# A change to a kernel

A Trainium2 kernel in raw Bass. Each change is traced through the code before it is run; then its result is given, and at the end why.

## The inputs

From the reference program:

~~~python
D_MODEL = 1024
BATCH = 1
SEQ = 256
DEPTH = 1
MIX_WIDTH = D_MODEL
FNET_WIDTH = MIX_WIDTH // 2
FNET_GROUPS = 4
FNET_GROUP_DIM = FNET_WIDTH // FNET_GROUPS
HEAD_DIM = 64
N_Q_HEADS = (MIX_WIDTH - FNET_WIDTH) // HEAD_DIM
N_KV_HEADS = 2
GQA_GROUP = N_Q_HEADS // N_KV_HEADS
ATTN_WIDTH = N_Q_HEADS * HEAD_DIM
KV_WIDTH = N_KV_HEADS * HEAD_DIM
IN_WIDTH = FNET_WIDTH + ATTN_WIDTH + 2 * KV_WIDTH
D_FF = 2752
GRID_W = 64
AXIS_DIM = HEAD_DIM // 2
ROPE_THETA = 10000.0
Q_BLOCK = 128
EPS = 1e-6
DEPTH_2 = 2
N_A = DEPTH_2 // 2
N_B = DEPTH_2 - N_A
CONV_W = 3
N_HEADS = 8
HEAD_DIM_2 = D_MODEL // N_HEADS
BLOCK = 256
TOPK = 3
Q_CHUNK = 32
ROT_DIM = HEAD_DIM_2 // 4
ROPE_THETA_2 = 500000.0
MEM_LEN = 256
MEM_HEADS = 4
MEM_HEAD_DIM = D_MODEL // MEM_HEADS
D_FF_2 = ((8 * D_MODEL + 3 * 256 - 1) // (3 * 256)) * 256
_drawn_inputs = setup_inputs
def setup_inputs(seed=0):
    out = dict(first_inputs(seed))
    for name, value in second_inputs(seed + 1).items():
        if name != "x":
            out[name + "_2"] = value
    return out
def setup_inputs(seed=0):
    import zlib
    import numpy as np
    out = dict(_drawn_inputs(seed))
    spreads = {}
    factors = {'fnet_b': 2.73,
     'q_norm': 8.0,
     'k_norm': 8.0,
     'norm_mem_2': 8.0,
     'norm_memkv_2': 8.0,
     'norm_ffn_2': 3.566,
     'norm_final_2': 2.799,
     'kv_norm_2': 8.0}
    for name, (base, spread) in spreads.items():
        noise = np.random.default_rng([zlib.crc32(name.encode()), seed]).standard_normal(out[name].shape)
        drawn = base * np.exp(spread * noise) if base else spread * noise
        out[name] = __import__('jax').numpy.asarray(drawn.astype(out[name].dtype))
    for name, factor in factors.items():
        out[name] = (out[name] * factor).astype(out[name].dtype)
    return out
~~~

## The kernel

This version passes the check below. Parts that the changes do not touch are left out, as marked.

~~~python
from contextlib import ExitStack
import numpy as np
import concourse.bass as bass
from concourse import mybir
F32 = mybir.dt.float32
F32R = mybir.dt.float32r
I32 = mybir.dt.int32
ALU = mybir.AluOpType
ACT = mybir.ActivationFunctionType
AX = mybir.AxisListType
P = 128
S = 256
D = 1024
KB = D // P
KP = KB // 2
NT = S // P
TILE = 16
RING = 3
FF = 22
PEEL = 4
EPS = 1e-6
# ... lines 22 to 29 stand in the diff
    ("gu0", FF), ("down0", FF // 2), ("w_in", 5), ("gqa", len(GQA)), ("w_out", KP),
    ("gu1", FF), ("down1", FF // 2), ("conv_in", 12), ("conv_out", KP),
    ("mem0", len(MEM0)), ("mem_o0", KP), ("gu2", FF), ("down2", FF // 2),
# ... lines 33 to 37 left out
FIRST, COUNT, ROT = {}, {}, {}
_t = _r = 0
for _name, _n in STREAM:
    FIRST[_name], COUNT[_name], ROT[_name] = _t, _n, _r
# ... lines 42 to 54 stand in the diff
           ("fnet_b", 4), ("q_norm", 1), ("k_norm", 1)]
CONSTS = [("rotate", P), ("head_ones", 2), ("ident", P), ("axial_cos", S), ("axial_sin", S), ("causal", P), ("inv_freq", 1)]
FOURIER = [("dft_feature", 2 * P), ("dft_cos", NT * S), ("dft_sin", NT * S)]
def columns(table):
    at, out = 0, {}
# ... lines 60 to 66 left out
SUMS = ["x0", "mem", "mix", "ffn2", "mix0", "mem0", "ffn0", "mix1", "mem1", "ffn1", "final"]
SUM = {n: i for i, n in enumerate(SUMS)}
# ... lines 69 to 75 left out
SCALE = {"gqa": GQ_DIM ** -0.5, "mem0": MEM_DIM ** -0.5, "moba": MOBA_DIM ** -0.5, "mem1": MEM_DIM ** -0.5}
# ... lines 77 to 85 left out
def program(nc, weights, x_t, mem_t, vectors, consts, fourier, fnet_w, positions, out_t):
    ctx = ExitStack()
    with ctx:
# ... lines 89 to 96 left out
        mem = sb("mem", [P, KB, S])
        work = sb("work", [P, KB, S])
# ... lines 99 to 102 left out
        h_hi = sb("h_hi", [P, FF, S], F32R)
        h_lo = sb("h_lo", [P, FF, S], F32R)
        q_t = sb("q_t", [P, KB, S])
        k_t = sb("k_t", [P, KB, S])
# ... lines 107 to 112 left out
        m_cos = sb("m_cos", [32, S])
        m_sin = sb("m_sin", [32, S])
        pos = m_cos[:].bitcast(I32)
        r_x = sb("r_x", [P, S])
# ... lines 117 to 126 left out
        probs = [scratch[:, 2 * i:2 * i + 2, :] for i in range(2)]
        probs_t = [scratch[:, 4 + 2 * i:6 + 2 * i, :] for i in range(2)]
        conv_s = [scratch[:, 0:2, :], scratch[:, 2:4, :]]
        tap_s = scratch[:, 4:6, :]
        gv_t, gk_t, f_w = q_t[:, 4, :], q_t[:, 5, :], q_t[:, 6:8, :].rearrange("p a (b d) -> p (a b) d", d=P)
        dft_feature = v_s[:, 0, 2 * P:4 * P]
        dft_cos = v_s[:, 0, 512:1024].rearrange("p (t s) -> p t s", t=NT)
        dft_sin = v_s[:, 1, 512:1024].rearrange("p (t s) -> p t s", t=NT)
        bank = [ctx.enter_context(nc.psum_tensor(f"bank{i}", [P, 2, S], F32)) for i in range(8)]
        rot = bank[0:3]
        stat_bank = bank[3]
        acc = bank[4:8]
        def v(name, i=0):
            if name == "gain2":
                return gain2[:, i:i + 1]
            a = VCOL[name][0] + i
            return vec[:, a:a + 1]
        def c(name):
            a, b = CCOL[name]
            return con[:, a:b]
        def both(t, n=2, rows=P):
            return t.rearrange("p (o s) -> p o s", o=1).to_broadcast([rows, n, S])
        def rows_of(tile, k0, k1):
            return tile.rearrange("p (m k) c -> p m k c", m=2)[:, :, k0:k1, :]
        def pair(b):
            return slice(2 * b, 2 * b + 2)
# ... lines 153 to 156 left out
        vec_landed, mem_landed, const_landed = sem("vec_landed"), sem("mem_landed"), sem("const_landed")
# ... lines 158 to 161 left out
        drained = sem("drained")
# ... lines 163 to 167 left out
        factor, spread, spread_read = sem("factor"), sem("spread"), sem("spread_read")
        linked = sem("linked")
        trig_ready, trig_done = sem("trig_ready"), sem("trig_done")
        qk_squared, qk_sum, qk_root, qk_spread, qk_normed, qk_rotated, qk_done = (
            sem(n) for n in ("qk_squared", "qk_sum", "qk_root", "qk_spread", "qk_normed", "qk_rotated", "qk_done"))
        v_turned, v_copied = sem("v_turned"), sem("v_copied")
        f_feat, f_feat_copied, f_seq, f_seq_copied, f_out, f_rounded, f_split = (
            sem(n) for n in ("f_feat", "f_feat_copied", "f_seq", "f_seq_copied", "f_out", "f_rounded", "f_split"))
# ... lines 176 to 179 left out
        rope_rotated, rope_done = sem("rope_rotated"), sem("rope_done")
# ... lines 181 to 187 stand in the diff
                if kind == "gqa":
# ... lines 189 to 195 left out
                else:
                    parts = PARTS[kind]
                    units.append(dict(q=[q_t[:, 2 * n + i, :] for i in range(2)],
                                      k=[k_t[:, 2 * n + i, :] for i in range(2)],
                                      v=[v_s[:, :, (2 * n + i) * P:(2 * n + i + 1) * P] for i in range(2)],
                                      rows=slice(0, P), blocks=(2 * n, 2 * n + 2), causal=False,
# ... lines 202 to 207 stand in the diff
            for b in range(KP):
                sp.dma_start(rows_of(raw[0][:], 2 * b, 2 * b + 2), rows_of(weights[0], 2 * b, 2 * b + 2)).then_inc(start_landed[b], 16)
            for i in range(2):
                a, b = i * KB // 2, (i + 1) * KB // 2
# ... lines 212 to 223 stand in the diff
                sp.dma_start(dst, fourier[:, a:b]).then_inc(fourier_landed, 16)
            sp.dma_start(f_w, fnet_w).then_inc(fourier_landed, 16)
            with sp.Fori(4, TILES // RING) as i:
                for s in range(RING):
                    sp.wait_ge(weight_lo, RING * i + s - RING + 1)
                    sp.dma_start(raw[s][:], weights[RING * i + s]).then_inc(landed[s], 16)
# ... lines 230 to 237 left out
        def _(pool):
# ... lines 239 to 241 left out
            for i, name in enumerate(FOLDED):
                for b in range(1, KP):
                    pool.wait_ge(squared, KP * SUM[name] + b + 1)
                    if b > 1:
                        pool.wait_ge(folded, (KP - 1) * i + b - 1)
                    pool.tensor_tensor(work[:, 0:2, :], work[:, 0:2, :], work[:, pair(b), :], ALU.add).then_inc(folded, 1)
        @block.tensor
        def _(pe):
            def products(out, hi, lo, rhs_hi, rhs_lo, first, last):
# ... lines 251 to 257 stand in the diff
                for k in range(*ks):
# ... lines 259 to 276 stand in the diff
                                      wh[:, k], wl[:, k], k == 0 and n == 0, k == KB - 1)
                if ks[1] == KB:
# ... lines 279 to 287 stand in the diff
                pe.wait_ge(ones_set, 2)
                if SUM[name]:
                    pe.wait_ge(spread_read, SUM[name])
                blocks, cols = (2, 1) if name in FOLD else (KB, 2) if name == "mix0" else (KB, 1)
                if name in FOLD:
                    pe.wait_ge(folded, (KP - 1) * (FOLD[name] + 1))
                for k in range(blocks):
                    if name not in FOLD and k % 2 == 0:
                        pe.wait_ge(squared, KP * SUM[name] + k // 2 + 1)
                    for n in range(NT):
                        mm = pe.matmul(stat_bank[:, 0, cols * n:cols * (n + 1)], work[:, k, n * P:(n + 1) * P],
                                       weigh[:, k, 0:cols], start=k == 0 and n == 0, stop=k == blocks - 1,
                                       skip_group_check=True)
                mm.then_inc(summed, 1)
            def spread_diagonal(count, half):
                pe.wait_ge(factor, count)
                for t in range(NT):
                    mm = pe.matmul(stat_bank[:, half, t * P:(t + 1) * P], ones[:], diag[:, t, :], start=True, stop=True)
# ... lines 306 to 324 stand in the diff
                        square_tile(3 * i + (t0 + PEEL + q), rot[(r0 + PEEL + q) % 3], xn_hi, xn_lo,
                                    slot=(t0 + PEEL + q) % RING)
            def down(n, early=None, late=None):
                t0 = FIRST[f"down{n}"]
# ... lines 329 to 351 left out
                pe.wait_ge(weight_lo, t0 + FF // 2)
                pe.wait_ge(h_split, FF * n + FF)
                blocks((t0 + FF // 2 - 1) % RING, FF - 2, [(k, m) for m in range(KB) for k in range(2)], False, True)
            def residual(name, ready):
# ... lines 356 to 374 stand in the diff
                        pe.wait_ge(a_exp, u - 1)
# ... lines 376 to 382 stand in the diff
                        keys = (t + 1) * P if a["causal"] else S
                        for i, (q, k) in enumerate(zip(a["q"], a["k"])):
                            mm = pe.matmul(acc[u % 2][:, t, 0:keys], q[:, t * P:(t + 1) * P], k[:, 0:keys],
                                           start=i == 0, stop=i == len(a["q"]) - 1)
# ... lines 387 to 398 stand in the diff
                    for t in range(NT):
                        for kt in range(t + 1 if a["causal"] else NT):
                            mm = pe.transpose(acc[2][:, kt, t * P:(t + 1) * P], probs[u % 2][:, t, kt * P:(kt + 1) * P],
                                              c("ident"))
# ... lines 403 to 408 stand in the diff
                    if u:
                        pe.wait_ge(a_split, u)
                    for i, val in enumerate(a["v"]):
                        for kt in range(NT):
                            q0 = kt * P if a["causal"] else 0
                            mm = pe.matmul(acc[3][:, i, q0:S], val[:, kt, :], probs_t[u % 2][:, kt, q0:S],
# ... lines 415 to 421 left out
            def head_sums():
                pe.wait_ge(qk_squared, 3)
                for t in range(NT):
                    for b in range(GQ_HEADS // 2):
                        at = GQ_HEADS * t + 2 * b
                        mm = pe.matmul(stat_bank[:, 0, at:at + 2], qk_sq[b][:, t * P:(t + 1) * P], c("head_ones"),
                                       start=True, stop=True)
# ... lines 429 to 437 stand in the diff
            def feature_sums(g):
                pe.wait_ge(drained, ROT["w_in"] + 5)
# ... lines 440 to 446 stand in the diff
            pe.wait_ge(qk_root, 1)
            for h in range(GQ_HEADS):
                b, rows = h // 2, slice(h % 2 * GQ_DIM, (h % 2 + 1) * GQ_DIM)
                for t in range(NT):
                    at = GQ_HEADS * t + h
                    mm = pe.matmul(acc[(b + 1) // 2][rows, (b + 1) % 2, t * P:(t + 1) * P],
                                   root[:, 1, at:at + 1].to_broadcast([P, GQ_DIM]), c("ident"), start=True, stop=True)
                if h in (1, 5, 9):
                    mm.then_inc(qk_spread, 1)
            for g in range(4):
                f_s = probs[g % 2]
                pe.wait_ge(f_feat_copied, g + 1)
# ... lines 459 to 466 stand in the diff
                    pe.wait_ge(qk_normed, g + 1)
                    if g:
# ... lines 469 to 479 stand in the diff
            gate_up(1, "ffn2")
# ... lines 481 to 521 stand in the diff
            down(3)
            sums("final")
            spread_factor("final")
        @block.scalar
        def _(act):
# ... lines 527 to 529 left out
            def split(t, slot=None, turn=None):
                if slot is None:
                    if t >= TILES:
                        return
                    slot, turn = t % RING, t // RING
                act.wait_ge(landed[slot], 16 * (turn if slot < 2 else turn + 1))
                if not isinstance(t, int) or t >= RING:
                    act.wait_ge(tile_done, t - (RING - 1))
                act.activation(w_hi[slot][:], raw[slot][:], ACT.Copy).then_inc(weight_hi, 1)
            def after(t):
                split(t + RING)
# ... lines 541 to 546 left out
            def squares(name, src):
                if SUM[name]:
                    act.wait_ge(summed, SUM[name])
                for b in range(KP):
                    square_pair(b, src)
# ... lines 552 to 558 left out
            def gate_up(n):
                t0, r0 = FIRST[f"gu{n}"], ROT[f"gu{n}"]
                def tile(t, j, buf, slot, turn):
                    split(t + RING, slot, turn)
                    act.wait_ge(drained, j + (r0 + 1))
                    act.activation(gu_s[buf][:, 0, :], gu_s[buf][:, 0, :], ACT.Silu).then_inc(gated, 1)
                    act.wait_ge(whole, j + (FF * n + 1))
# ... lines 566 to 571 stand in the diff
                        tile(3 * i + t, 3 * i + (PEEL + q), (PEEL + q) % 3, t % RING, i + (t // RING + 1))
            def down_splits(n):
                t0 = FIRST[f"down{n}"]
# ... lines 575 to 578 left out
            def attention(kind):
                u0, units, scale = UNIT0[kind], plan(kind), SCALE[kind]
                def exponentials(n):
                    u, a = u0 + n, units[n]
                    act.wait_ge(a_max, u + 1)
                    if u >= 2:
                        act.wait_ge(a_turned, u - 1)
                    for t in range(NT):
                        keys = (t + 1) * P if a["causal"] else S
                        e = act.activation(probs[u % 2][:, t, 0:keys], acc[u % 2][:, t, 0:keys], ACT.Exp, scale=scale,
# ... lines 589 to 599 stand in the diff
                        act.wait_ge(a_out, u - 1)
                    if a["causal"]:
                        act.activation(probs_t[u % 2][:, 0, :], acc[2][:, 0, :], ACT.Copy)
# ... lines 603 to 608 stand in the diff
            def start(i, tile, k0, k1, last):
                act.wait_ge(start_landed[i], 16)
                act.activation(rows_of(w_hi[tile][:], k0, k1), rows_of(raw[tile][:], k0, k1),
                               ACT.Copy).then_inc(weight_hi if last else start_hi, 1)
# ... lines 613 to 619 left out
# ... lines 620 to 627 stand in the diff
            act.wait_ge(trig_ready, 1)
            act.activation(m_sin[:], scratch[0:32, 6, :], ACT.Sin).then_inc(trig_done, 1)
# ... lines 630 to 644 stand in the diff
            for g in range(4):
# ... lines 646 to 659 stand in the diff
# ... lines 660 to 703 left out
        def _(dve):
            links = [0]
            def link(e):
                links[0] += 1
                e.then_inc(linked, 1)
                dve.wait_ge(linked, links[0])
            def split(t, slot=None):
                if slot is None:
                    if t >= TILES:
                        return
                    slot = t % RING
                dve.wait_ge(weight_hi, t + 1)
                dve.tensor_tensor(w_lo[slot][:], raw[slot][:], w_hi[slot][:].bitcast(F32), ALU.subtract).then_inc(weight_lo, 1)
            def after(t):
                split(t + RING - 1)
# ... lines 719 to 759 left out
            def spread_to(name, r):
                dve.wait_ge(spread, SUM[name] + (2 if SUM[name] > SUM["mix0"] else 1))
                dve.tensor_copy(r[:], stat_bank[:, 1, :]).then_inc(spread_read, 1)
                dve.wait_ge(spread_read, SUM[name] + 1)
            def gate_up(n, name):
                t0, r0 = FIRST[f"gu{n}"], ROT[f"gu{n}"]
                def scaled(t, buf, block_of):
                    dve.wait_ge(tile_done, t + 1)
                    dve.tensor_tensor(gu_s[buf], rot[block_of][:], both(r_x[:]), ALU.mult).then_inc(drained, 1)
# ... lines 769 to 771 left out
# ... lines 772 to 785 stand in the diff
# ... lines 786 to 800 left out
            def part(kind, j):
                what, i = PARTS[kind][j]
                t, src = FIRST[kind] + j, rot[(ROT[kind] + j) % 3]
                of_memory = kind != "moba" and what != "q"
                dve.wait_ge(tile_done, t + 1)
                if what == "v":
                    col = col_m if of_memory else col_x
                    for n in range(NT):
                        e = dve.tensor_scalar(v_s[:, n, 2 * P * i:2 * P * (i + 1)], src[:, n, :], col[:, n:n + 1], None, ALU.mult)
                else:
# ... lines 811 to 818 stand in the diff
                    top, low = small[:, u % 2, 0, :], small[:, u % 2, 1, :]
                    dve.wait_ge(a_scores, u + 1)
                    if a["causal"]:
                        own = [acc[u % 2][:, t, t * P:(t + 1) * P] for t in range(NT)]
                        dve.tensor_tensor(own[0], own[0], c("causal"), ALU.add)
                        link(dve.tensor_tensor(own[1], own[1], c("causal"), ALU.add))
                        for t in range(NT):
                            e = dve.tensor_reduce(top[:, t:t + 1], acc[u % 2][:, t, 0:(t + 1) * P], AX.X, ALU.max)
                        link(e)
                    else:
                        link(dve.tensor_reduce(top, acc[u % 2][:], AX.X, ALU.max))
                    dve.tensor_scalar(low, top, -scale, None, ALU.mult).then_inc(a_max, 1)
                def normalise(n):
                    u, a = u0 + n, units[n]
                    dve.wait_ge(a_exp, u + 1)
                    link(dve.reciprocal(small[:, u % 2, 3, :], small[:, u % 2, 2, :]))
                    for t in range(NT):
                        keys = (t + 1) * P if a["causal"] else S
                        pr = probs[u % 2][:, t, 0:keys]
                        e = dve.tensor_scalar(pr, pr, small[:, u % 2, 3, t:t + 1], None, ALU.mult)
                    e.then_inc(a_probs, 1)
                def rest(n):
                    u, a = u0 + n, units[n]
                    b0, b1 = a["blocks"]
# ... lines 843 to 859 stand in the diff
# ... lines 860 to 867 left out
# ... lines 868 to 875 stand in the diff
            dve.wait_ge(mem_landed, 16)
            factors("mem", col_m)
# ... lines 878 to 894 left out
            def qkf(j):
                src = rot[(ROT["w_in"] + j) % 3]
                dve.wait_ge(tile_done, FIRST["w_in"] + j + 1)
                if j == 0:
                    dve.tensor_tensor(gk_t, src[:, 0, :], r_x[:], ALU.mult)
                    e = dve.tensor_tensor(gv_t, src[:, 1, :], r_x[:], ALU.mult)
                else:
# ... lines 902 to 915 stand in the diff
            after(FIRST["w_in"] + 3)
            def head_norm_rope(g):
                n = 1 if g == 0 else 2
                part_t = q_t[:, 5:6, :] if g == 0 else q_t[:, 2 * g - 2:2 * g, :]
                inv = acc[0][:, 1:2, :] if g == 0 else acc[g][:]
                dve.wait_ge(qk_spread, g + 1)
                dve.scalar_tensor_tensor(part_t, part_t, v("q_norm" if g else "k_norm"), inv, ALU.mult, ALU.mult).then_inc(qk_normed, 1)
# ... lines 923 to 925 left out
                link(dve.tensor_tensor(tmp, stat_bank[:, 0:n, :], both(c("axial_sin"), n), ALU.mult))
                dve.tensor_tensor(part_t, part_t, tmp, ALU.add).then_inc(qk_done, 1)
            for g in range(4):
# ... lines 929 to 937 stand in the diff
# ... lines 938 to 942 left out
            dve.wait_ge(summed, SUM["mix0"] + 1)
# ... lines 944 to 956 left out
            for p in range(KP):
# ... lines 958 to 978 left out
                dve.tensor_tensor(h_lo[:, pair(p), :], tap_s, h_hi[:, pair(p), :].bitcast(F32), ALU.subtract).then_inc(y_split, 1)
                if p == 0:
                    dve.wait_ge(spread, SUM["mix0"] + 2)
                    for k in range(KB):
                        e = dve.scalar_tensor_tensor(x[:, k, :], x[:, k, :], v("final_norm", k), stat_bank[:, 0, :], ALU.mult, ALU.mult)
                    e.then_inc(spread_read, 1)
            stream("conv_out", "norm_mem0", "mem0")
# ... lines 986 to 995 stand in the diff
# ... lines 996 to 1001 left out
            stream("down2", "kv_norm", "kv")
# ... lines 1003 to 1027 stand in the diff
            stream("mem_o1", "norm_ffn1", "ffn1")
# ... lines 1029 to 1047 left out
    both = [np.pad(a, ((0, 0), (0, pad))).reshape(D, FF, 1, P) for a in (gate, up)]
    return column_blocks(np.concatenate(both, axis=2).reshape(D, 2 * FF * P))
# ... lines 1050 to 1061 left out
    rotate = np.zeros((P, P))
# ... lines 1063 to 1074 left out
        dft_feature=np.concatenate([cf, sf], 1), dft_cos=by_tile(cs * ortho), dft_sin=by_tile(-ss * ortho), rotate=rotate,
# ... lines 1076 to 1085 left out
    w_in = np.concatenate([k, val, q[:, head_cols], f], axis=1)
# ... lines 1087 to 1109 left out
    for kind, parts in PARTS.items():
# ... lines 1111 to 1136 left out
~~~

## The check

Each version is built for the chip and then run in the instruction-level simulator with its race detector on. The run must end, and the outputs must be finite and agree with the reference within bounds. A version can fail by a data race, a semaphore race, a deadlock, NaN or inf, wrong values, a read of memory that it has not written, or a refusal by the build. The simulator fills memory that was never written with NaN and refuses most reads of bytes that still belong to an earlier tile.

## Change 1, to the kernel above

~~~diff
--- before.py
+++ after.py
@@ -22,8 +22,8 @@
 GQ_DIM, MEM_DIM, MOBA_DIM = 64, 256, 128
 GQ_HEADS = 10
 MEM0 = [("v", 0), ("q", 0), ("q", 1), ("q", 2), ("q", 3), ("v", 1), ("v", 2), ("v", 3)]
-MOBA = [(m, j) for m in "kqv" for j in range(KP)]
-MEM1 = [("k", 0), ("q", 0), ("k", 1), ("q", 1), ("k", 2), ("q", 2), ("v", 0), ("k", 3), ("q", 3), ("v", 1), ("v", 2), ("v", 3)]
+MOBA = [("k", 0), ("k", 1), ("q", 0), ("q", 1), ("v", 0), ("k", 2), ("q", 2), ("v", 1), ("k", 3), ("q", 3), ("v", 2), ("v", 3)]
+MEM1 = [("k", 0), ("k", 1), ("q", 0), ("q", 1), ("v", 0), ("k", 2), ("q", 2), ("k", 3), ("q", 3), ("v", 1), ("v", 2), ("v", 3)]
 GQA = [("k", j) for j in range(KP)]
 PARTS = {"gqa": GQA, "mem0": MEM0, "moba": MOBA, "mem1": MEM1}
 STREAM = [
@@ -42,13 +42,21 @@
     _t += _n
     _r += 0 if _name in WRITE else _n
 TILES = _t
-AHEAD = {"gqa": 0, "mem0": 4, "moba": 8, "mem1": 4}
-BETWEEN = {
-    "gqa": {0: [0], 2: [1], 4: [2], 6: [3]},
-    "mem0": {0: [4], 1: [5], 2: [6], 3: [7]},
-    "moba": {0: [8], 2: [9], 4: [10], 6: [11]},
-    "mem1": {0: [4, 5, 6], 1: [7, 8, 9], 2: [10], 3: [11]},
+AHEAD = {"gqa": 1, "mem0": 4, "moba": 5, "mem1": 5}
+PIECES = {
+    "gqa": {0: ([(1, 0, 3)], [(1, 3, 6)]), 1: ([], [(1, 6, 8), (2, 0, 1)]), 2: ([], [(2, 1, 4)]), 3: ([], [(2, 4, 7)]),
+            4: ([], [(2, 7, 8), (3, 0, 2)]), 5: ([], [(3, 2, 4)]), 6: ([], [(3, 4, 6)]), 7: ([], [(3, 6, 8)])},
+    "mem0": {0: ([(4, 0, 4)], [(4, 4, 8), (5, 0, 4)]), 1: ([], [(5, 4, 8), (6, 0, 4)]), 2: ([], [(6, 4, 8), (7, 0, 5)]),
+             3: ([(7, 5, 8)], [])},
+    "moba": {0: ([(5, 0, 4)], [(5, 4, 8), (6, 0, 6)]),
+             1: ([], [("k", 2), (6, 6, 8), (7, 0, 4), ("q", 2), (7, 4, 6)]),
+             2: ([], [(7, 6, 8), (8, 0, 8)]),
+             3: ([], [(9, 0, 2), ("k", 3), (9, 2, 8), (10, 0, 2), ("q", 3), (10, 2, 4)]),
+             4: ([], [(10, 4, 8), (11, 0, 2)]), 5: ([], [(11, 2, 5)]), 6: ([(11, 5, 8)], [])},
+    "mem1": {0: ([(5, 0, 8), (6, 0, 8), (7, 0, 2)], [(7, 2, 8), (8, 0, 8)]), 1: ([], [(9, 0, 8), (10, 0, 3)]),
+             2: ([], [(10, 3, 8), (11, 0, 4)]), 3: ([(11, 4, 8)], [])},
 }
+ROPES = [("k", 0), ("k", 1), ("q", 0), ("q", 1), ("k", 2), ("q", 2), ("k", 3), ("q", 3)]
 VECTORS = [("ffn1_norm", KB), ("mix_norm", KB), ("ffn2_norm", KB), ("final_norm", KB), ("norm_mix0", KB),
            ("norm_mix1", KB), ("norm_mem0", KB), ("norm_mem1", KB), ("norm_memkv0", KB), ("norm_memkv1", KB),
            ("norm_ffn0", KB), ("norm_ffn1", KB), ("norm_final", KB), ("kv_norm", KB), ("conv_w", 3 * KB),
@@ -181,7 +189,6 @@
         out_ready, stored = sem("out_ready"), sem("stored")
         CONST_DMAS = 2 * 16
         FOURIER_DMAS = 4 * 16
-        ROPE = {"k": 0, "q": KP}
         def plan(kind):
             units = []
             for n in range(UNITS[kind]):
@@ -202,6 +209,8 @@
                                       qk_tile=max(parts.index(p) for p in (("q", n), ("k", n)) if p in parts),
                                       v_tile=parts.index(("v", n))))
             return units
+        def ended(kind, n, i):
+            return [piece[0] for piece in PIECES[kind].get(n, ([], []))[i] if piece[-1] == KB]
         block = ctx.enter_context(nc.Block())
         @block.sync
         def _(sp):
@@ -212,12 +221,12 @@
                 sp.dma_start(rows_of(raw[1][:], a, b), rows_of(weights[1], a, b)).then_inc(start_landed[KP + i], 16)
             sp.dma_start(raw[2][:], weights[2]).then_inc(landed[2], 16)
             sp.dma_start(con[:], consts).then_inc(const_landed, 16)
+            sp.dma_start(mem[:], mem_t).then_inc(mem_landed, 16)
             sp.dma_start(pos, positions).then_inc(const_landed, 16)
             with sp.Fori(1, 4) as i:
                 for s in range(RING):
                     sp.wait_ge(weight_lo, RING * i + s - RING + 1)
                     sp.dma_start(raw[s][:], weights[RING * i + s]).then_inc(landed[s], 16)
-            sp.dma_start(mem[:], mem_t).then_inc(mem_landed, 16)
             for name, dst in (("dft_feature", v_s[:, 0, 256:512]), ("dft_cos", v_s[:, 0, 512:1024]),
                               ("dft_sin", v_s[:, 1, 512:1024])):
                 a, b = FCOL[name]
@@ -251,7 +260,7 @@
                 pe.matmul(out, hi, rhs_hi, start=first, stop=False, skip_group_check=True)
                 pe.matmul(out, hi, rhs_lo, start=False, stop=False, skip_group_check=True)
                 return pe.matmul(out, lo, rhs_hi, start=False, stop=last, skip_group_check=True)
-            def square_tile(t, out, a_hi, a_lo, slot=None, ready=None, midway=None, in_parts=False, ks=(0, KB)):
+            def square_tile(t, out, a_hi, a_lo, slot=None, ready=None, beside={}, in_parts=False, ks=(0, KB)):
                 slot = t % RING if slot is None else slot
                 if ks[0] == 0 and not in_parts:
                     pe.wait_ge(weight_lo, t + 1)
@@ -259,18 +268,20 @@
                     if ready is not None:
                         for s, value in ready(k):
                             pe.wait_ge(s, value)
-                    if midway is not None and k == KB - 3:
-                        midway()
+                    if k in beside:
+                        beside[k]()
                     for m in range(2):
                         mm = products(out[:, m, :], w_hi[slot][:, m * KB + k, :], w_lo[slot][:, m * KB + k, :],
                                       a_hi[:, k, :], a_lo[:, k, :], k == 0 and m == 0, k == KB - 1)
                 if ks[1] == KB:
                     mm.then_inc(tile_done, 1)
-            def value_tile(t, out, a_hi, a_lo, ks=(0, KB)):
+            def value_tile(t, out, a_hi, a_lo, beside={}, ks=(0, KB)):
                 wh, wl = (w[t % RING][:].rearrange("p (m k) c -> p k m c", m=2) for w in (w_hi, w_lo))
                 if ks[0] == 0:
                     pe.wait_ge(weight_lo, t + 1)
                 for k in range(*ks):
+                    if k in beside:
+                        beside[k]()
                     for n in range(NT):
                         o = out[:, n, :].rearrange("p (m c) -> p m c", m=2)
                         mm = products(o, a_hi[:, k, n * P:(n + 1) * P], a_lo[:, k, n * P:(n + 1) * P],
@@ -279,9 +290,9 @@
                     mm.then_inc(tile_done, 1)
             def operand(name):
                 return lambda k: [(split_done, KP * OPERAND[name] + k // 2 + 1)] if k % 2 == 0 else []
-            def rotating(name, j):
+            def rotating(name, j, fresh=True):
                 r = ROT[name] + j
-                if r >= 3:
+                if r >= 3 and fresh:
                     pe.wait_ge(drained, r - 2)
                 return rot[r % 3]
             def sums(name):
@@ -306,19 +317,18 @@
                 mm.then_inc(spread, 1)
             def spread_factor(name):
                 spread_diagonal(SUM[name] + (2 if SUM[name] > SUM["mix0"] else 1), 1)
+            def norm(name):
+                return {1: {3: lambda: sums(name)}, 2: {2: lambda: spread_factor(name)}}
             def gate_up(n, name):
                 phase = f"gu{n}"
                 t0, r0 = FIRST[phase], ROT[phase]
-                at = 1 if n == 0 else 0
                 for j in range(PEEL):
                     ready = operand(name) if j == 0 else None
                     if n == 0 and j < 2:
                         ready = ((lambda k: operand(name)(k) + ([(start_lo, k // 2 + 1)] if k in (0, 2, 4) else [(weight_lo, 1)] if k == 6 else []))
                                  if j == 0 else (lambda k: [(start_lo, KP)] if k == 0 else [(weight_lo, 2)] if k == KB // 2 else []))
                     square_tile(t0 + j, rotating(phase, j), xn_hi, xn_lo, ready=ready, in_parts=n == 0 and j < 2,
-                                midway=(lambda: spread_factor(name)) if j == at + 1 else None)
-                    if j == at:
-                        sums(name)
+                                beside=norm(name).get(j, {}))
                 with pe.Fori(0, (FF - PEEL) // 3) as i:
                     for q in range(3):
                         pe.wait_ge(drained, 3 * i + (r0 + PEEL + q - 2))
@@ -356,19 +366,34 @@
                 pe.wait_ge(written, KP * WRITE[name])
                 for b in range(KP):
                     square_tile(FIRST[name] + b, acc[b], h_hi, h_lo, ready=ready if b == 0 else None)
-            def part(kind, j, **more):
+            def part(kind, j, ks=(0, KB), **more):
                 what = PARTS[kind][j][0]
-                t, out = FIRST[kind] + j, rotating(kind, j)
+                t, out = FIRST[kind] + j, rotating(kind, j, ks[0] == 0)
                 if kind == "moba":
                     src = (h_hi[:, KB:2 * KB, :], h_lo[:, KB:2 * KB, :]) if what == "q" else (xn_hi, xn_lo)
                 else:
                     src = (xn_hi, xn_lo) if what == "q" else (mn_hi, mn_lo)
                 if what == "v":
-                    value_tile(t, out, *src)
+                    value_tile(t, out, *src, ks=ks, beside=more.get("beside", {}))
                 else:
-                    square_tile(t, out, *src, **more)
-            def attention(kind, after_first=None):
+                    square_tile(t, out, *src, ks=ks, **more)
+            def rotate_group(what, j):
+                g, part_t = ROPES.index((what, j)), k_t if what == "k" else q_t
+                pe.wait_ge(drained, ROT["moba"] + MOBA.index((what, j)) + 1)
+                if g:
+                    pe.wait_ge(rope_done, g)
+                else:
+                    pe.wait_ge(spread_read, SUM["mix1"] + 1)
+                pe.matmul(stat_bank[0:32], c("rotate")[0:32, 0:32], part_t[0:32, pair(j), :],
+                          start=True, stop=True).then_inc(rope_rotated, 1)
+            def attention(kind):
                 u0, units = UNIT0[kind], plan(kind)
+                def pieces(n, i):
+                    for piece in PIECES[kind].get(n, ([], []))[i]:
+                        if piece in ROPES:
+                            rotate_group(*piece)
+                        else:
+                            part(kind, piece[0], ks=piece[1:])
                 def scores(n):
                     u, a = u0 + n, units[n]
                     if u >= 2:
@@ -376,7 +401,7 @@
                     if "qk_tile" in a:
                         pe.wait_ge(drained, ROT[kind] + a["qk_tile"] + 1)
                     if kind == "moba":
-                        pe.wait_ge(rope_done, KP + n // 2 + 1)
+                        pe.wait_ge(rope_done, ROPES.index(("q", n // 2)) + 1)
                     if kind == "gqa":
                         pe.wait_ge(qk_done, 2 if n < 4 else 3)
                     for t in range(NT):
@@ -387,12 +412,9 @@
                     mm.then_inc(a_scores, 1)
                 scores(0)
                 scores(1)
-                if after_first:
-                    after_first()
                 for n, a in enumerate(units):
                     u = u0 + n
-                    for j in BETWEEN[kind].get(n, []):
-                        part(kind, j)
+                    pieces(n, 0)
                     pe.wait_ge(a_probs, u + 1)
                     if u:
                         pe.wait_ge(a_turned_copied, u)
@@ -403,6 +425,7 @@
                     mm.then_inc(a_turned, 1)
                     if n + 2 < len(units):
                         scores(n + 2)
+                    pieces(n, 1)
                     if "v_tile" in a:
                         pe.wait_ge(drained, ROT[kind] + a["v_tile"] + 1)
                     pe.wait_ge(a_turned_copied, u + 1)
@@ -429,9 +452,7 @@
                 mm.then_inc(qk_sum, 1)
             for j in range(5):
                 square_tile(FIRST["w_in"] + j, rotating("w_in", j), xn_hi, xn_lo, ready=operand("mix") if j == 0 else None,
-                            midway=(None, lambda: spread_factor("mix"), None, None, head_sums)[j])
-                if j == 0:
-                    sums("mix")
+                            beside={**norm("mix"), 3: {5: head_sums}}.get(j, {}))
             for n in range(NT):
                 mm = pe.transpose(acc[3][:, 0, n * P:(n + 1) * P], gv_t[:, n * P:(n + 1) * P], c("ident"))
             mm.then_inc(v_turned, 1)
@@ -440,7 +461,7 @@
                 if g:
                     pe.wait_ge(f_feat_copied, g)
                 for n in range(NT):
-                    mm = pe.matmul(rot[0][:, n, :], work[:, g, n * P:(n + 1) * P], dft_feature, start=True, stop=True)
+                    mm = pe.matmul(rot[1][:, n, :], work[:, g, n * P:(n + 1) * P], dft_feature, start=True, stop=True)
                 mm.then_inc(f_feat, 1)
             pe.wait_ge(fourier_landed, FOURIER_DMAS)
             feature_sums(0)
@@ -459,8 +480,8 @@
                 if g:
                     pe.wait_ge(f_seq_copied, g)
                 for n in range(NT):
-                    pe.matmul(rot[1][:, 0, :], f_s[:, n, 0:P], dft_cos[:, n, :], start=n == 0, stop=False)
-                    mm = pe.matmul(rot[1][:, 0, :], f_s[:, n, P:2 * P], dft_sin[:, n, :], start=False, stop=n == NT - 1)
+                    pe.matmul(rot[2][:, 0, :], f_s[:, n, 0:P], dft_cos[:, n, :], start=n == 0, stop=False)
+                    mm = pe.matmul(rot[2][:, 0, :], f_s[:, n, P:2 * P], dft_sin[:, n, :], start=False, stop=n == NT - 1)
                 mm.then_inc(f_seq, 1)
                 if g < 3:
                     feature_sums(g + 1)
@@ -469,11 +490,13 @@
                         pe.wait_ge(qk_done, g)
                     dst = stat_bank[:, 0, :] if g == 0 else stat_bank[:]
                     pe.matmul(dst, c("rotate"), qk[g], start=True, stop=True).then_inc(qk_rotated, 1)
+                part("gqa", 0, ks=(2 * g, 2 * g + 2))
                 pe.wait_ge(f_seq_copied, g + 1)
                 if g:
                     pe.wait_ge(f_split, g)
-                pe.matmul(rot[2][:, 0, :], f_w[:, g, :], probs_t[g % 2][:, 0, :], start=True, stop=True).then_inc(f_out, 1)
-            pe.wait_ge(v_copied, 1)
+                else:
+                    pe.wait_ge(v_copied, 1)
+                pe.matmul(acc[3][:, 1, :], f_w[:, g, :], probs_t[g % 2][:, 0, :], start=True, stop=True).then_inc(f_out, 1)
             pe.wait_ge(f_split, 4)
             attention("gqa")
             residual("w_out", lambda k: [(f_split, 4)] if k == 0 else [(a_split, UNIT0["gqa"] + 2 * (k - 3))] if k >= 4 else [])
@@ -481,41 +504,25 @@
             down(1)
             for j in range(COUNT["conv_in"]):
                 square_tile(FIRST["conv_in"] + j, rotating("conv_in", j), xn_hi, xn_lo, ready=operand("mix0") if j == 0 else None,
-                            midway=(None, lambda: spread_factor("mix0"), lambda: spread_diagonal(SUM["mix0"] + 2, 0))[j] if j < 3 else None)
+                            beside={1: {5: lambda: spread_factor("mix0")}, 2: {5: lambda: spread_diagonal(SUM["mix0"] + 2, 0)}}.get(j, {}))
                 if j == 0:
                     sums("mix0")
             residual("conv_out", lambda k: [(y_split, k // 2 + 1)])
             def memory_attention(layer):
                 kind = f"mem{layer}"
+                first = PARTS[kind].index(("q", 0))
                 for j in range(AHEAD[kind]):
-                    part(kind, j, ready=operand(kind) if j == 1 else None,
-                         midway=(lambda: spread_factor(kind)) if j == 1 else None) if j else part(kind, j)
-                    if j == 0:
-                        sums(kind)
+                    part(kind, j, ready=operand(kind) if j == first else None, beside=norm(kind).get(j, {}))
                 attention(kind)
                 residual(f"mem_o{layer}", lambda k: [(a_split, UNIT0[kind] + k // 2 + 1)])
             memory_attention(0)
             gate_up(2, "ffn0")
             down(2)
-            def rotate_group(what, part_t, j):
-                g = ROPE[what] + j
-                pe.wait_ge(drained, ROT["moba"] + MOBA.index((what, j)) + 1)
-                if g:
-                    pe.wait_ge(rope_done, g)
-                else:
-                    pe.wait_ge(spread_read, SUM["mix1"] + 1)
-                pe.matmul(stat_bank[0:32], c("rotate")[0:32, 0:32], part_t[0:32, pair(j), :],
-                          start=True, stop=True).then_inc(rope_rotated, 1)
             for j in range(AHEAD["moba"]):
-                part("moba", j, ready=operand("kv") if j == 0 else operand("mix1") if j == KP else None,
-                     midway=(lambda: spread_factor("mix1")) if j == 1 else None)
-                if j == 0:
-                    sums("mix1")
-                elif j > 1:
-                    what, i = MOBA[j - 2]
-                    rotate_group(what, k_t if what == "k" else q_t, i)
-            rotate_group("q", q_t, KP - 2)
-            attention("moba", after_first=lambda: rotate_group("q", q_t, KP - 1))
+                part("moba", j, ready={0: operand("kv"), 2: operand("mix1")}.get(j),
+                     beside={**norm("mix1"), 3: {2: lambda: rotate_group("k", 0), 6: lambda: rotate_group("k", 1)},
+                             4: {2: lambda: rotate_group("q", 0), 6: lambda: rotate_group("q", 1)}}.get(j, {}))
+            attention("moba")
             residual("moba_o", lambda k: [(a_split, UNIT0["moba"] + k + 1)])
             memory_attention(1)
             gate_up(3, "ffn1")
@@ -566,6 +573,9 @@
                     act.activation(h_hi[:, j, :], gu_s[buf][:, 0, :], ACT.Copy).then_inc(h_rounded, 1)
                 for j in range(PEEL):
                     tile(t0 + j, j, j % 3, (t0 + j) % RING, (t0 + j) // RING + 1)
+                if n == 0:
+                    act.wait_ge(mem_landed, 16)
+                    squares("mem", mem)
                 with act.Fori(0, (FF - PEEL) // 3) as i:
                     for q in range(3):
                         t = t0 + PEEL + q
@@ -589,11 +599,10 @@
                                            bias=small[:, u % 2, 1, t:t + 1], accum_out=small[:, u % 2, 2, t:t + 1])
                     e.then_inc(a_exp, 1)
                 exponentials(0)
+                exponentials(1)
                 for n, a in enumerate(units):
                     u = u0 + n
-                    if n + 1 < len(units):
-                        exponentials(n + 1)
-                    for j in BETWEEN[kind].get(n, []):
+                    for j in ended(kind, n, 0):
                         after(FIRST[kind] + j)
                     act.wait_ge(a_turned, u + 1)
                     if u >= 2:
@@ -603,6 +612,10 @@
                         act.activation(probs_t[u % 2][:, 1, P:S], acc[2][:, 1, P:S], ACT.Copy).then_inc(a_turned_copied, 1)
                     else:
                         act.activation(probs_t[u % 2], acc[2][:], ACT.Copy).then_inc(a_turned_copied, 1)
+                    if n + 2 < len(units):
+                        exponentials(n + 2)
+                    for j in ended(kind, n, 1):
+                        after(FIRST[kind] + j)
                     act.wait_ge(a_out, u + 1)
                     b0, b1 = a["blocks"]
                     act.activation(h_hi[a["rows"], b0:b1, :], acc[3][a["rows"], 0:b1 - b0, :], ACT.Copy).then_inc(a_rounded, 1)
@@ -620,8 +633,6 @@
             squares("x0", x)
             split(2, 2, 0)
             gate_up(0)
-            act.wait_ge(mem_landed, 16)
-            squares("mem", mem)
             after(FIRST["down0"])
             for b in range(KP):
                 round_pair(b, mem, "norm_memkv0", mn_hi)
@@ -630,15 +641,14 @@
             act.activation(m_cos[:], scratch[0:32, 7, :], ACT.Sin).then_inc(trig_done, 1)
             down_splits(0)
             stream("down0", "mix_norm", "mix")
-            after(FIRST["w_in"] - 1)
-            after(FIRST["w_in"])
+            for t in range(-1, 2):
+                after(FIRST["w_in"] + t)
             for g in range(3):
                 act.wait_ge(drained, ROT["w_in"] + g + 1)
                 src = gk_t if g == 0 else q_t[:, 2 * g - 2:2 * g, :]
                 dst = (work[:, 4, :], work[:, 5:7, :], scratch[:, 6:8, :])[g]
                 act.activation(dst, src, ACT.Square).then_inc(qk_squared, 1)
-                if g:
-                    after(FIRST["w_in"] + g)
+            after(FIRST["w_in"] + 2)
             act.wait_ge(v_turned, 1)
             act.activation(v_s[:, :, 0:P], acc[3][:, 0, :].rearrange("p (t d) -> p t d", t=NT), ACT.Copy).then_inc(v_copied, 1)
             after(FIRST["w_in"] + 3)
@@ -646,14 +656,16 @@
                 act.wait_ge(f_feat, g + 1)
                 if g >= 2:
                     act.wait_ge(f_seq, g - 1)
-                act.activation(probs[g % 2], rot[0][:], ACT.Copy).then_inc(f_feat_copied, 1)
+                act.activation(probs[g % 2], rot[1][:], ACT.Copy).then_inc(f_feat_copied, 1)
                 act.wait_ge(f_seq, g + 1)
                 if g >= 2:
                     act.wait_ge(f_out, g - 1)
-                act.activation(probs_t[g % 2][:, 0, :], rot[1][:, 0, :], ACT.Copy).then_inc(f_seq_copied, 1)
+                act.activation(probs_t[g % 2][:, 0, :], rot[2][:, 0, :], ACT.Copy).then_inc(f_seq_copied, 1)
                 act.wait_ge(f_out, g + 1)
-                act.activation(h_hi[:, g, :], rot[2][:, 0, :], ACT.Identity, bias=v("fnet_b", g)).then_inc(f_rounded, 1)
-            after(FIRST["w_in"] + 4)
+                act.activation(h_hi[:, g, :], acc[3][:, 1, :], ACT.Identity, bias=v("fnet_b", g)).then_inc(f_rounded, 1)
+                if g == 1:
+                    after(FIRST["w_in"] + 4)
+            after(FIRST["gqa"])
             attention("gqa")
             stream("w_out", "ffn2_norm", "ffn2")
             after(FIRST["gu1"] - 1)
@@ -772,14 +784,13 @@
                 def rest(j, buf, count):
                     dve.wait_ge(h_rounded, count)
                     dve.tensor_tensor(h_lo[:, j, :], gu_s[buf][:, 0, :], h_hi[:, j, :].bitcast(F32), ALU.subtract).then_inc(h_split, 1)
+                after(t0)
                 factors(name, col_x)
+                after(t0 + 1)
+                spread_to(name, r_x)
                 for j in range(PEEL):
-                    if j == 0:
-                        if n:
-                            after(t0)
-                        spread_to(name, r_x)
                     scaled(t0 + j, j % 3, (r0 + j) % 3)
-                    if j > 1 or n and j:
+                    if j > 1:
                         after(t0 + j)
                     multiplied(j, j % 3)
                     if j:
@@ -811,8 +822,17 @@
                     dst = k_t if what == "k" else q_t
                     e = dve.tensor_tensor(dst[:, pair(i), :], src[:], both((r_m if of_memory else r_x)[:]), ALU.mult)
                 e.then_inc(drained, 1)
-                after(t)
-            def attention(kind, after_first=None):
+            def turn_group(what, j):
+                g, part_t = ROPES.index((what, j)), k_t if what == "k" else q_t
+                head = part_t[0:32, pair(j), :]
+                tmp = work[0:32, 0:2, :]
+                if g == 0:
+                    dve.wait_ge(trig_done, 2)
+                dve.wait_ge(rope_rotated, g + 1)
+                dve.tensor_tensor(head, head, both(m_cos[:], 2, 32), ALU.mult)
+                link(dve.tensor_tensor(tmp, stat_bank[0:32], both(m_sin[:], 2, 32), ALU.mult))
+                dve.tensor_tensor(head, head, tmp, ALU.add).then_inc(rope_done, 1)
+            def attention(kind):
                 u0, units, scale = UNIT0[kind], plan(kind), SCALE[kind]
                 def maxima(n):
                     u, a = u0 + n, units[n]
@@ -843,17 +863,25 @@
                     dve.wait_ge(a_rounded, u + 1)
                     dve.tensor_tensor(h_lo[a["rows"], b0:b1, :], acc[3][a["rows"], 0:b1 - b0, :],
                                       h_hi[a["rows"], b0:b1, :].bitcast(F32), ALU.subtract).then_inc(a_split, 1)
+                def pieces(n, i):
+                    for piece in PIECES[kind].get(n, ([], []))[i]:
+                        if piece in ROPES:
+                            turn_group(*piece)
+                        elif piece[-1] == KB:
+                            part(kind, piece[0])
+                            after(FIRST[kind] + piece[0])
                 maxima(0)
-                if after_first:
-                    after_first()
+                maxima(1)
+                normalise(0)
                 for n in range(len(units)):
-                    if n + 1 < len(units):
-                        maxima(n + 1)
-                    normalise(n)
                     if n:
                         rest(n - 1)
-                    for j in BETWEEN[kind].get(n, []):
-                        part(kind, j)
+                    if n + 1 < len(units):
+                        normalise(n + 1)
+                    pieces(n, 0)
+                    if n + 2 < len(units):
+                        maxima(n + 2)
+                    pieces(n, 1)
                 rest(len(units) - 1)
             def start(tile, k0, k1, sem_hi, count, sem_lo):
                 dve.wait_ge(sem_hi, count)
@@ -868,8 +896,6 @@
             a, b = VCOL["final_norm"][0], VCOL["norm_mix0"][0]
             dve.tensor_tensor(gain2[:], vec[:, a:a + KB], vec[:, b:b + KB], ALU.mult)
             dve.tensor_tensor(weigh[:, :, 1], vec[:, a:a + KB], vec[:, a:a + KB], ALU.mult)
-            split(2)
-            split(3)
             dve.wait_ge(const_landed, CONST_DMAS)
             gate_up(0, "x0")
             after(FIRST["down0"])
@@ -902,14 +928,14 @@
                     dst = q_t[:, 2 * j - 2:2 * j, :] if j < 3 else work[:, 2 * j - 6:2 * j - 4, :]
                     e = dve.tensor_tensor(dst, src[:], both(r_x[:]), ALU.mult)
                 e.then_inc(drained, 1)
+            after(FIRST["w_in"])
             factors("mix", col_x)
-            after(FIRST["w_in"])
+            after(FIRST["w_in"] + 1)
             spread_to("mix", r_x)
             for j in range(5):
                 qkf(j)
-                if j in (1, 2):
+                if j == 2:
                     after(FIRST["w_in"] + j)
-                if j == 3:
                     dve.wait_ge(qk_sum, 1)
                     link(dve.tensor_scalar(root[:, 0, :], stat_bank[:, 0, 0:2 * GQ_HEADS], 1.0 / GQ_DIM, EPS, ALU.mult, ALU.add))
                     inverse_root(2 * GQ_HEADS, done=qk_root)
@@ -929,9 +955,12 @@
                 if g < 3:
                     head_norm_rope(g)
                 dve.wait_ge(f_rounded, g + 1)
-                dve.scalar_tensor_tensor(h_lo[:, g, :], rot[2][:, 0, :], v("fnet_b", g), h_hi[:, g, :].bitcast(F32),
+                dve.scalar_tensor_tensor(h_lo[:, g, :], acc[3][:, 1, :], v("fnet_b", g), h_hi[:, g, :].bitcast(F32),
                                          ALU.add, ALU.subtract).then_inc(f_split, 1)
-            after(FIRST["w_in"] + 4)
+                if g == 2:
+                    after(FIRST["w_in"] + 4)
+            part("gqa", 0)
+            after(FIRST["gqa"])
             attention("gqa")
             stream("w_out", "ffn2_norm", "ffn2")
             after(FIRST["gu1"] - 1)
@@ -986,10 +1015,14 @@
             after(FIRST["mem0"] - 1)
             def memory_attention(kind):
                 part(kind, 0)
+                after(FIRST[kind])
                 factors(kind, col_x)
+                after(FIRST[kind] + 1)
                 spread_to(kind, r_x)
                 for j in range(1, AHEAD[kind]):
                     part(kind, j)
+                    if j > 1:
+                        after(FIRST[kind] + j)
                 attention(kind)
             memory_attention("mem0")
             stream("mem_o0", "norm_ffn0", "ffn0")
@@ -1003,25 +1036,18 @@
             after(FIRST["moba"] - 1)
             for b in range(KP):
                 rest_pair("mix1", b, x, "norm_mix1", h_hi[:, KB:2 * KB, :], h_lo[:, KB:2 * KB, :])
+            after(FIRST["moba"])
             factors("mix1", col_x)
+            after(FIRST["moba"] + 1)
             spread_to("mix1", r_x)
-            def turn_group(what, part_t, j):
-                g = ROPE[what] + j
-                head = part_t[0:32, pair(j), :]
-                tmp = work[0:32, 0:2, :]
-                if g == 0:
-                    dve.wait_ge(trig_done, 2)
-                dve.wait_ge(rope_rotated, g + 1)
-                dve.tensor_tensor(head, head, both(m_cos[:], 2, 32), ALU.mult)
-                link(dve.tensor_tensor(tmp, stat_bank[0:32], both(m_sin[:], 2, 32), ALU.mult))
-                dve.tensor_tensor(head, head, tmp, ALU.add).then_inc(rope_done, 1)
             for j in range(AHEAD["moba"]):
                 part("moba", j)
                 if j > 1:
-                    what, i = MOBA[j - 2]
-                    turn_group(what, k_t if what == "k" else q_t, i)
-            turn_group("q", q_t, KP - 2)
-            attention("moba", after_first=lambda: turn_group("q", q_t, KP - 1))
+                    after(FIRST["moba"] + j)
+                if j in (2, 3):
+                    turn_group("kq"[j - 2], 0)
+                    turn_group("kq"[j - 2], 1)
+            attention("moba")
             stream("moba_o", "norm_mem1", "mem1")
             after(FIRST["mem1"] - 1)
             memory_attention("mem1")
~~~

### Trace

1. Hunks in order.
- `MOBA` and `MEM1` are reordered; `BETWEEN` becomes `PIECES` (k ranges of a tile); `AHEAD` changes; `ROPES` is new; `ended` is added.
- SP: the `mem` load moves before the weight Fori.
- PE: `midway` becomes `beside`; `norm(name)` puts `sums` in tile 1 at k=3 and `spread_factor` in tile 2 at k=2; `part` takes `ks`; `rotate_group` moves; attention uses `pieces`.
- PE w_in: head sums move to tile 3. The Fourier chain moves to rot[1], rot[2] and `acc[3][:, 1, :]`; gqa tile 0 runs inside it.
- ACT: squares of `mem` move into `gate_up(0)`; two exponentials run ahead; weight splits shift.
- DVE: splits shift; `maxima` and `normalise` run further ahead; `turn_group` and `part` follow `PIECES`.

2. The `mem` load has no wait before its issue. ACT takes `act.wait_ge(mem_landed, 16)` and `squares` takes `summed` 1, so `work` is overwritten only after the x0 sums. Those sums are in PE tile 1, which needs the start splits, the x0 squares and Pool's `ones_set` and `folded`. No cycle forms.

3. Could `gate_up(0)` lose a weight split? DVE `after(t)` is `split(t+2)`. It runs split(2), factors, split(3), `spread_to`, then split(4) at j=2. Each tile is covered once. PE tile 2 needs `weight_lo` 3, supplied before factors. split(3) needs `weight_hi` 4; ACT makes it in its first gate tile after `tile_done` 1. PE tile 3 needs `drained` 1; its spread lies in tile 2, so it is already available. For n>0, `after(t0)` and `after(t0+1)` still occur once.

4. w_in: rotating indices are 22..26, in banks 1,2,0,1,2. DVE runs splits for local tiles 2 and 3 around factors, tile 4 at j=2, then waits `qk_sum`. PE tile 3 at k=5 waits `qk_squared` 3, and ACT's third square needs `drained` for j=2, incremented just before. ACT's early split of local tile 4 needs two w_in tiles done. PE tile 3 can start because tile 0 is drained. This closes.

5. gqa tile 0 is index 27, rot[0]. `part("gqa", 0, ks=(2 * g, 2 * g + 2))` starts at k=0 and ends at k=8. Its `weight_lo` comes from DVE `after(FIRST["w_in"] + 3)`, before the g loop. ACT's matching split is `after(FIRST["w_in"] + 2)`, before `v_turned`. Later calls pass `fresh` false and correctly skip the reset and weight wait. Splits for gqa 1, 2 and 3 on ACT wait for w_in tile 4, w_in tile 5, then gqa 0; the last is requested after the g loop. No circular wait appears.

6. Fourier banks: `feature_sums` waits all five w_in drains, so rot[1] and rot[2] are free. ACT's `f_feat_copied` and `f_seq_copied`, each 4 by the last trip, are waited by PE before gqa tile 1 (index 28, rot[1]) and tile 2 (rot[2]). `acc[3]` held the V transpose; for g=0 PE waits `v_copied` before writing its other half. For g=1, 2 and 3 it waits `f_split` 1, 2 and 3. DVE reads this bank after `f_rounded`, so ACT and DVE do not read together. Head inverse roots use only acc[0], acc[1], acc[2].

7. Attention pipelining: exp(n+2) overwrites probs of n. Its `a_turned` wait covers unit n. Its accumulator overwrites `small[:, u % 2, 2, :]`, already read because turning n required `a_probs`. maxima(n+2) overwrites the bias only after scores(n+2), which waited exp(n). normalise(1) needs only exp(1), issued upfront after maxima(1). rest(n-1) needs AV n-1, whose value tile, if any, DVE drained by its previous iteration. Last trip: normalise(7) in moba iteration 6 has exp(7) from ACT iteration 5. Closed.

8. `mem1` n=0 is the tightest list. PE does tiles 5, 6 and k 0..1 of 7 before waiting `a_probs`. The tile 7 split comes from DVE `after(+5)`, which follows normalise(1); that depends on scores(1) only. ACT makes hi 7 in the ahead work if its unprinted loop follows `AHEAD`, then hi 8 and 9 after tiles 5 and 6. scores(2) needs drains through tile 6; DVE supplies them before maxima(2). Tile 8 has `weight_lo` from `after(+6)`. scores(3) needs tile 8, finished at n=0. Values 9, 10 and 11 finish at n=1, 2 and 3, on time.

9. `mem0`: q3 is tile 4, complete at n=0, while scores(3) runs at n=1. Values 5, 6, 7 end at n=1, 2, 3. gqa tiles 1, 2, 3 end at n=1, 4, 7, with each lower split two tiles earlier. Every list covers k 0..8 once.

10. `moba` ahead: k0,k1,q0,q1,v0. PE tile 3 rotates k0,k1; DVE turns them after part 2. PE tile 4 rotates q0,q1, needing drains 3 and 4; DVE has done part 3. Tile 4 is a value tile, and `value_tile` now receives `beside`. Operand mix1 is attached to j=2, the first q. `rope_done` targets are 3, 4, 6, 8 for q0..q3, and each k precedes its q.

11. `moba` middle: at n=1, k2 and q2 turn; scores(4) at n=2 waits 6. At n=3, k3 and q3 turn; scores(6) at n=4 waits 8. DVE performs the same sequence. Tile 8 begins at n=2 with its split from tile 6's DVE handling; tile 11 begins at n=4 with its split from tile 9. `v2` ends at n=4 and `v3` before turning unit 6. The tuple test distinguishes ropes, and `ended` sees a last item of 2 or 3, never 8. `stat_bank` and `work[0:32, 0:2, :]` are serialised by `rope_done`.

12. Could the reorder leave a stale index? The printed plan branch uses `parts.index`; a moba value index in the unprinted lines cannot be read. The host loop iterates `PARTS.items()`. ACT's unprinted ahead loops are in the same position.

13. Partial tiles interleave with other matmuls, but their groups stay open in a private rotating bank. As the Trainium skill's PSUM page states, the first flag clears only its own bank and quadrants, so scores, transposes and stat writes do not disturb them. `rotating` waits cover every fresh bank, together with the `f_feat_copied` and `f_seq_copied` waits of step 6 for gqa tiles 1 and 2.

14. Forecast: no fault follows from printed lines. The riskiest new access is the Fourier output in acc[3] beside the V copy, closed by `pe.wait_ge(v_copied, 1)` and `f_split`. The remaining risk is an unseen index or split loop, which would most likely show as a hang.

Verdict before the run: it passes the check (chance of passing: 83 in 100).

### Result

The version passed the check.

## Why change 1 passed

A near version deadlocked:

~~~text
DeadlockException: Deadlock detected!
simulate(): machine quiescent with 53 timeline(s) still parked — deadlock:
  core 0 I-10253: parked on SemWait { wait: SyncWait { sync_type: semaphore, id: 121, ant_name: Some("weight_hi"), wait_mode: sem_ge_imm, wait_value: Some(165), wait_reg: None }, receive_overhead_ns: 7 }
  core 0 I-10563: parked on SemWait { wait: SyncWait { sync_type: semaphore, id: 122, ant_name: Some("weight_lo"), wait_mode: sem_ge_reg, wait_value: None, wait_reg: Some("SP_tmp_106") }, receive_overhead_ns: 0 }
[cut]
~~~

From that version to this one:

~~~diff
--- before.py
+++ after.py
@@ -603,4 +603,6 @@
                 for n, a in enumerate(units):
                     u = u0 + n
+                    for j in ended(kind, n, 0):
+                        after(FIRST[kind] + j)
                     act.wait_ge(a_turned, u + 1)
                     if u >= 2:
@@ -613,5 +615,5 @@
                     if n + 2 < len(units):
                         exponentials(n + 2)
-                    for j in ended(kind, n, 0) + ended(kind, n, 1):
+                    for j in ended(kind, n, 1):
                         after(FIRST[kind] + j)
                     act.wait_ge(a_out, u + 1)
~~~

The easiest place to break is unit 0 of `mem1`, where PE must finish tiles 5 and 6 before it waits `a_probs`. DVE's `pieces(0, 0)` ends with `after(FIRST[kind] + 6)`, the low split of tile 8. That waits for ACT's high split of tile 8, and only then does DVE reach `maxima(2)`. ACT makes that high split in `after(FIRST[kind] + 5)`. Here `for j in ended(kind, n, 0)` stands before `act.wait_ge(a_turned, u + 1)`, so ACT needs only the landed weights and tile 5 done. PE supplies tile 5 without that split.

In the near version the same call came after `exponentials(n + 2)`. ACT then waited in `exponentials(2)` for `a_max` from `maxima(2)`, DVE waited for tile 8's `weight_hi`, and neither could move.

The message fits. If `moba` and `moba_o` (12 and 4 tiles) come next in the partly unprinted `STREAM`, `mem1` starts at 156, tile 8 is global tile 164, and its split waits `weight_hi` 165. SP's parked `weight_lo` wait is likely a consequence.

Only this first list of `mem1` ends tiles before a later `maxima`. The first lists of `mem0` unit 3, `mem1` unit 3 and `moba` unit 6 end a tile with no unit n+2 left. The rule comes from the code: in-order queues and semaphore waits.

On a chip. No chip run of this version is shown, and a pass in the simulator leaves that open.

The trace in hindsight. The forecast was right. No step's conclusion proved false here, but step 5 misnumbers two waits: ACT's splits for gqa 1 and 2 wait for `w_in` local tiles 3 and 4 in the numbering of step 4, not 4 and 5. Step 8 came nearest: it chose the tight list and had ACT make "hi 8 and 9 after tiles 5 and 6". It did not ask whether ACT reaches those splits before `exponentials(2)`, which is the order that decides the case. Step 7 followed the exponentials and maxima but left the weight splits out of the loop. Steps 8 and 12 rested in part on the unprinted ACT loops over `AHEAD`. The pass settles those loops for the simulator, along with the unprinted value index.

To carry over. When matmul pieces are interleaved into an attention pipeline run two units ahead, trace ACT's and DVE's instruction orders together: each weight high split that DVE waits for before `maxima(n + 2)` must stand on ACT before `exponentials(n + 2)`.
